# Pool and convolution mixer, two-choice expert feed-forward and final RMS normalization

A Trainium2 kernel in raw Bass, and a series of changes to it. Each change is traced through the code, then its result is given.

The kernel normalizes 1056 tokens in nine row tiles, runs pooling and convolution branches with gates, projects the result and adds the residual into `x1`. It then normalizes again, stores the rows to `H2`, computes router logits and gives every token two slots in a table `TAB` in HBM. For each of 32 experts per round `pool` gathers token rows into `X`, `pe` transposes and multiplies them with weights held in four rotating buffers, `act` and `dve` share the copies out of PSUM, and `pool` scatters `Y` to `YK`. At the end `sp` loads the two expert rows of each token into `yy`, `dve` adds them to `x1` with the weights `wts`, and a final RMS norm precedes the store. All buffers sit at fixed offsets, many of them sharing bytes over time, and explicit semaphores order the accesses between the engine programs.

## The inputs

The reference program's inputs, by name, type and shape:

~~~text
x_prompt: float32 [1, 1024, 1024]
x_sample: float32 [1, 32, 1024]
state_pool: float32 [1, 1, 15, 512]
state_conv: float32 [1, 1, 30, 512]
g_mix: float32 [1, 1024]
w_in: float32 [1, 1024, 3584]
w_pool_grp: float32 [1, 4, 128, 128]
pool_scale: float32 [1, 512]
w_pool_out: float32 [1, 512, 1024]
w_dw: float32 [1, 31, 512]
b_dw: float32 [1, 512]
ln_g: float32 [1, 512]
ln_b: float32 [1, 512]
w_conv_out: float32 [1, 512, 1024]
w_out: float32 [1, 1024, 1024]
g_ffn: float32 [1, 1024]
w_rg: float32 [1, 1024, 4]
b_rg: float32 [1, 4]
w_re: float32 [1, 1024, 32]
b_re: float32 [1, 32]
w_gate: float32 [1, 4, 8, 1024, 256]
w_up: float32 [1, 4, 8, 1024, 256]
w_down: float32 [1, 4, 8, 256, 1024]
g_final: float32 [1024]
~~~

## The kernel

This version passes the check below. Parts that the changes do not touch are left out, as marked.

~~~python
from contextlib import ExitStack
import concourse.bass as bass
from concourse import mybir
ACT = mybir.ActivationFunctionType
ALU = mybir.AluOpType
AX = mybir.AxisListType
F32 = mybir.dt.float32
F32R = mybir.dt.float32r
U32 = mybir.dt.uint32
I32 = mybir.dt.int32
P = 128
D = 1024
KD = D // P
SEQ = 1024
DEC = 32
T = SEQ + DEC
TILES = (T + P - 1) // P
LAST = T - (TILES - 1) * P
CH = T // 3
CHUNKS = 3
D_POOL = 512
D_CONV = 512
GR = D_POOL // P
PH = 15
CW = 31
HIST = CW - 1
UW = PH + SEQ + PH + DEC
VW = HIST + SEQ + HIST + DEC
CWID = SEQ + HIST + DEC
G = 4
E = 8
GE = G * E
F = 256
KF = F // P
NR = G + GE
PASSES = (T + P - 1) // P
SLOTS = PASSES * GE * P
NOWHERE = 1.0e6
WB = 4
RMS_EPS = 1e-6
LN_EPS = 1e-5
def build(nc, I, O):
    with ExitStack() as ctx:
        def sem(name):
            return ctx.enter_context(nc.semaphore(name))
        cursor = [16512]
        def region(nbytes):
            o = cursor[0]
            cursor[0] += (nbytes + 31) // 32 * 32
            assert cursor[0] <= 229344, cursor
            return o
        def at(name, shape, dt, offset):
            return nc.alloc_sbuf_tensor_at(name, shape, dt, offset=offset)
        def small(name, shape, dt=F32):
            n = 4
            for s in shape[1:]:
                n *= s
            return at(name, shape, dt, region(n))
        HT = KD * T
# ... lines 60 to 69 left out
        U = at("U", [P, GR, UW], F32, r_uv)
        V = at("V", [P, GR, VW], F32, r_uv + GR * UW * 4)
        C = at("C", [P, GR, CWID], F32, r_uv)
# ... lines 73 to 89 left out
        M = at("M", [P, KD, T], F32, r_m)
        x1 = at("x1", [P, TILES, D], F32, r_m)
        S = at("S", [P, 2, T], F32, r_s)
# ... lines 93 to 114 left out
        L = at("L", [P, TILES, NR], F32, r_w + 21792)
        squares2 = at("squares2", [P, D], F32, r_s + 4096)
        cur = [r_wo]
        def const(name, shape, dt=F32, start=None):
            if start is not None:
                cur[0] = start
            n = 4
            for v in shape[1:]:
                n *= v
            o = cur[0]
            cur[0] += (n + 31) // 32 * 32
            return at(name, shape, dt, o)
# ... lines 127 to 157 left out
        np_f = const("np_f", [P, 1])
        assert cur[0] <= r_w + 16384
        Ek = [const("Ek0", [P, TILES, G, E], start=r_s), const("Ek1", [P, TILES, G, E])]
        A = const("A", [P, TILES, GE])
        tmp32 = const("tmp32", [P, TILES, G, E])
        Acum = const("Acum", [P, TILES + 1, GE])
        tab = const("tab", [P, P, 2])
        assert cur[0] <= r_s + 8448
        w_off = [r_h, r_h + 24576, r_uv, r_yp]
        wgu = [at(f"wgu{u}", [P, KD, 2 * F], F32, w_off[u]) for u in range(WB)]
        wdn = [at(f"wdn{u}", [P, KF, D], F32, w_off[u] + 16384) for u in range(WB)]
        X = at("X", [P, 4, D], F32, r_h + 49152)
        Y = at("Y", [P, 2, D], F32, r_uv + 24576)
        XT = at("XT", [P, 2, KD, P], F32, r_yp + 24576)
        sg = at("sg", [P, 2, F], F32, r_w)
        act_ = at("act_", [P, 2, F], F32, r_w + 2048)
        AT = at("AT", [P, 2, KF, P], F32, r_w + 4096)
        yy = at("yy", [P, TILES, 2, D], F32, r_uv)
        assert r_uv + TILES * 2 * D * 4 <= r_w + 24576
        wts = const("wts", [P, TILES, 2], start=r_h + 65536)
        g_idx = const("g_idx", [P, GE])
        s_idx = const("s_idx", [P, GE])
        g_now = const("g_now", [P, 4], U32)
        s_now = const("s_now", [P, 2], U32)
        np_i = const("np_i", [P, 1], I32)
        assert cur[0] <= r_m
        g_fin_b = at("g_fin_b", [P, D], F32, r_wo)
        sq3 = at("sq3", [P, 2, D], F32, r_s)
        H2 = nc.dram_tensor("H2", (T, D), F32, kind="Internal").ap()
        TAB = nc.dram_tensor("TAB", (SLOTS, 2), F32, kind="Internal").ap()
        YK = nc.dram_tensor("YK", (2 * T, D), F32, kind="Internal").ap()
        ps = ctx.enter_context(nc.psum_tensor("ps", [P, 8, 512], F32))
# ... lines 190 to 237 left out
        s_xr = [sem("s_xr0"), sem("s_xr1")]
        s_res = sem("s_res")
        s_ti = sem("s_ti")
        s_rc = sem("s_rc")
        s_rb = sem("s_rb")
        s_sq2 = sem("s_sq2")
        s_std2 = sem("s_std2")
        s_rs2 = sem("s_rs2")
        s_h2 = sem("s_h2")
        s_h2st = [sem("s_h2st0"), sem("s_h2st1")]
        s_h2T = sem("s_h2T")
        s_h2c = sem("s_h2c")
        s_lg = sem("s_lg")
        s_rt = sem("s_rt")
        s_ra = sem("s_ra")
        s_re = sem("s_re")
        s_cum = sem("s_cum")
        s_rk = sem("s_rk")
        s_np = sem("s_np")
# ... lines 257 to 261 left out
        s_ix = sem("s_ix")
        s_tx = sem("s_tx")
        s_xtA = sem("s_xtA")
        s_xtD = sem("s_xtD")
# ... lines 266 to 274 left out
        s_f1 = sem("s_f1")
        s_tab0 = sem("s_tab0")
        s_sc = sem("s_sc")
        s_gfin = sem("s_gfin")
        s_fq = sem("s_fq")
        s_fs = sem("s_fs")
        s_fr = sem("s_fr")
        s_fa = sem("s_fa")
        s_fo = sem("s_fo")
        s_one = sem("s_one")
        s_tri = sem("s_tri")
        s_ct = sem("s_ct")
        s_wl = [sem(f"s_wl{u}") for u in range(WB)]
        s_xg = [sem(f"s_xg{u}") for u in range(4)]
        s_ys = [sem("s_ys0"), sem("s_ys1")]
        s_yy = [sem(f"s_yy{t}") for t in range(TILES)]
        s_fx = sem("s_fx")
        w_in_v = I["w_in"][0].rearrange("(k p) m -> p k m", p=P)
        xp = I["x_prompt"][0]
        block = ctx.enter_context(nc.Block())
        def x_rows(t):
            return (xp[t * P:(t + 1) * P, :], P) if t < TILES - 1 else (I["x_sample"][0], LAST)
        def wait(eng, s, v):
            if not isinstance(v, int) or v > 0:
                eng.wait_ge(s, v)
        def groups(eng, step, p):
            for u in range(WB):
                step(p, 0, u)
            with eng.Fori(1, GE // WB - 1) as i:
                for u in range(WB):
                    step(p, i, u)
            for u in range(WB):
                step(p, GE // WB - 1, u)
        def rounds(eng, one):
            one(0)
            eng.wait_ge(s_np, 1)
            n = eng.value_load(np_i[0:1, 0:1], min_val=1, max_val=PASSES)
            with eng.If(n > 1):
                with eng.Fori(1, n) as p:
                    one(p)
            return n
        def runs(c, hist):
            a, b = c * CH, (c + 1) * CH
            out = []
            if a < SEQ:
                e = min(b, SEQ)
                out.append((0, hist + a, e - a))
            if b > SEQ:
                s = max(a, SEQ)
                out.append((s - a, 2 * hist + s, b - s))
            return out
        NU, NV = GR, 2 * GR
        NG = NU + NV
        NB = NG + 1
        NC = NB + 2 * KD
        NP = NC + 2 * KD
        GATE_P = D_POOL + 2 * D_CONV
        GATE_C = GATE_P + D
        A_TAPS = 7
        B_TAPS = 3
# ... lines 335 to 337 left out
        LN_PIECES = [(0, 512), (512, 512), (SEQ + HIST, DEC)]
        C_RUNS = [(0, 0, SEQ), (SEQ + HIST, SEQ, DEC)]
        BIAS, LN_G, LN_B, SCALE = 0, GR, 2 * GR, 3 * GR
        @block.sync
        def _(sp):
# ... lines 343 to 357 left out
            def panel(n, s, col, src=w_in_v, K=KD):
                sp.wait_ge(s_wlo, n - 1)
                sp.dma_start(w_raw[:, s, 0:K], src[:, :, bass.ds(col, P)]).then_inc(s_w[s], 16)
# ... lines 361 to 380 left out
            def wo_quarter(h, q):
                n = 4 * h + q - 1
                sp.wait_ge(s_wolo, n)
                sp.dma_start(wo_raw[:], w_out_v[:, bass.ds(2 * q - 2, 2), h * 512:(h + 1) * 512]).then_inc(s_wo, 16)
# ... lines 385 to 392 left out
            sp.wait_ge(s_free[0], (NP + 1) // 2)
            sp.dma_start(g_ffn_b[:], I["g_ffn"][0].partition_broadcast(P)).then_inc(s_rc, 16)
            sp.dma_start(w_r[:, :, 0:G], I["w_rg"][0].rearrange("(p c) g -> p c g", p=P)).then_inc(s_rc, 16)
            sp.dma_start(w_r[:, :, G:NR], I["w_re"][0].rearrange("(p c) g -> p c g", p=P)).then_inc(s_rc, 16)
            sp.dma_start(b_r[:, 0:G], I["b_rg"][0].partition_broadcast(P)).then_inc(s_rc, 16)
            sp.dma_start(b_r[:, G:NR], I["b_re"][0].partition_broadcast(P)).then_inc(s_rc, 16)
            def h2_store(t):
                n = P if t < TILES - 1 else LAST
                sp.wait_ge(s_h2, t + 1)
                sp.dma_start(H2[t * P:t * P + n, :], h2[0:n, t % 2, :]).then_inc(s_h2st[t % 2], 16)
            def store(t):
                n = P if t < TILES - 1 else LAST
                dst = O["y_prompt"][0, t * P:(t + 1) * P, :] if t < TILES - 1 else O["y_sample"][0]
                sp.wait_ge(s_fo, t + 1)
                sp.dma_start(dst, x1[0:n, t, :]).then_inc(s_out, 16)
            gate_v = I["w_gate"][0].rearrange("g e (p c) f -> (g e) p c f", p=P)
            up_v = I["w_up"][0].rearrange("g e (p c) f -> (g e) p c f", p=P)
            down_v = I["w_down"][0].rearrange("g e (p c) d -> (g e) p c d", p=P)
            for n in range(2 * TILES):
# ... lines 412 to 415 left out
                sp.dma_start(xr[0:rows, n % 2, :], src[:, h * 512:(h + 1) * 512]).then_inc(s_xr[n % 2], 16)
                if h == 1 and t >= 2:
                    h2_store(t - 2)
            h2_store(TILES - 2)
            h2_store(TILES - 1)
            def load(e, it, u):
                wait(sp, s_down, it - WB + 1)
                for src, dst in ((gate_v, wgu[u][:, :, 0:F]), (up_v, wgu[u][:, :, F:2 * F]), (down_v, wdn[u][:])):
                    s1 = src[e] if isinstance(e, int) else src[bass.ds(e, 1)].rearrange("a p k f -> (a p) k f")
                    sp.dma_start(dst, s1).then_inc(s_wl[u], 16)
            sp.wait_ge(s_o, 2 * TILES)
            def tab_load(p):
                sp.wait_ge(s_tab0, 1)
                sp.wait_ge(s_tabw, 16 * 2 * TILES)
                wait(sp, s_tabT, p)
                if isinstance(p, int):
                    src = TAB[p * GE * P:(p + 1) * GE * P, :]
                else:
                    src = TAB[bass.ds(p * (GE * P), GE * P), :]
                sp.dma_start(tab[0:GE, :, :], src.rearrange("(e s) c -> e s c", s=P)).then_inc(s_tabl, 16)
            for u in range(WB):
                load(u, u, u)
            tab_load(0)
            sp.dma_start(g_fin_b[:], I["g_final"].partition_broadcast(P)).then_inc(s_gfin, 16)
            with sp.Fori(1, GE // WB) as i:
                for u in range(WB):
# ... lines 442 to 445 left out
                with sp.Fori(1, n_pass) as p:
                    tab_load(p)
                    with sp.Fori(0, GE // WB) as i:
                        for u in range(WB):
                            load(i * WB + u, p * GE + i * WB + u, u)
            for b in range(2):
                sp.wait_ge(s_ys[b], n_pass * (8 * GE))
            for t in range(TILES):
                n = P if t < TILES - 1 else LAST
                sp.dma_start(yy[0:n, t], YK.rearrange("(k t) d -> t k d", k=2)[t * P:t * P + n]).then_inc(s_yy[t], 16)
            for t in range(TILES):
                store(t)
            sp.wait_ge(s_out, 16 * TILES)
            sp.wait_ge(s_tail, 64)
        @block.gpsimd
        def _(pool):
            pool.memset(ident[:], 0.0).then_inc(s_zero, 1)
            pool.memset(tab_init[:], NOWHERE).then_inc(s_ti, 1)
            pool.wait_ge(s_zero, 1)
            pool.affine_select(out=ident[:], in_=ident[:], compare_op=ALU.not_equal, fill=1.0,
                               base=0, pattern=[[-1, P]], channel_multiplier=1).then_inc(s_ident, 1)
# ... lines 467 to 478 left out
            def link(op):
                done[0] += 1
                op.then_inc(s_pool, 1)
                pool.wait_ge(s_pool, done[0])
# ... lines 483 to 506 left out
            link(pool.tensor_copy(pay[:], pay_i[:]))
            pool.tensor_scalar(thr[:], io[:, 0:PASSES - 1], float(P), float(P), ALU.mult, ALU.add)
            pool.tensor_scalar(ebase[:], io[:], float(P), None, ALU.mult)
            link(pool.tensor_scalar(valid[:], pay[:, TILES - 1, 0, 0:1], float(T), None, ALU.is_lt))
            pool.wait_ge(s_var, len(LN_PIECES))
            pool.memset(ln_mean[:], 1.0).then_inc(s_one, 1)
            pool.wait_ge(s_o, 2 * TILES)
            pool.memset(X[:], 0.0).then_inc(s_ct, 1)
            pool.sem_inc(s_tri, 1)
            pool.wait_ge(s_slot, 1)
            pool.wait_ge(s_tabi, 16)
            for t in range(TILES):
                n = P if t < TILES - 1 else LAST
                for k in range(2):
                    pool.indirect_dma_start(out=TAB, out_offset=bass.IndirectOffsetOnAxis(ap=slot_u[0:n, t, k:k + 1], axis=0),
                                            in_=pay[0:n, t, k, :], in_offset=None).then_inc(s_tabw, 16)
            pool.wait_ge(s_h2st[0], 16 * ((TILES + 1) // 2))
            pool.wait_ge(s_h2st[1], 16 * (TILES // 2))
            pool.wait_ge(s_ct, 1)
            g_bound = pool.alloc_register("g_bound")
            s_bound = pool.alloc_register("s_bound")
            def gather(p, i, u):
                pool.wait_ge(s_gc, p * GE + i * WB + u + 1)
                pool.reg_add(g_bound, pool.zero_reg, T - 1)
                pool.indirect_dma_start(out=X[:, u, :], out_offset=None, in_=H2,
                                        in_offset=bass.IndirectOffsetOnAxis(ap=g_now[:, u:u + 1], axis=0),
                                        bounds_check=g_bound, oob_is_err=False).then_inc(s_xg[u], 16)
            def scatter(p, i, u):
                it, b = p * GE + i * WB + u, u % 2
                pool.wait_ge(s_yA, it + 1)
                pool.wait_ge(s_yD, it + 1)
                pool.reg_add(s_bound, pool.zero_reg, 2 * T - 1)
                pool.indirect_dma_start(out=YK, out_offset=bass.IndirectOffsetOnAxis(ap=s_now[:, b:b + 1], axis=0),
                                        in_=Y[:, b, :], in_offset=None,
                                        bounds_check=s_bound, oob_is_err=False).then_inc(s_ys[b], 16)
            def ahead(p, i, u):
                gather(p, i + (u + 3) // WB, (u + 3) % WB)
                scatter(p, i, u)
            def one(p):
                for u in range(3):
                    gather(p, 0, u)
                for u in range(WB):
                    ahead(p, 0, u)
                with pool.Fori(1, GE // WB - 1) as i:
                    for u in range(WB):
                        ahead(p, i, u)
                gather(p, GE // WB - 1, WB - 1)
                for u in range(WB):
                    scatter(p, GE // WB - 1, u)
            rounds(pool, one)
            pool.wait_ge(s_gfin, 16)
            for t in range(TILES):
                n = P if t < TILES - 1 else LAST
                pool.wait_ge(s_fx, t + 1)
                pool.tensor_tensor(x1[0:n, t, :], x1[0:n, t, :], g_fin_b[0:n, :], ALU.mult).then_inc(s_fo, 1)
        @block.scalar
        def _(act):
            def h_hi_copy(t):
                n = P if t < TILES - 1 else LAST
                act.wait_ge(s_xT, t + 1)
                b = 2 * (t % 3)
                for q in range(2):
                    src = ps[:, b + q, :].rearrange("p (k t) -> p k t", k=4)[:, :, 0:n]
                    a = act.activation(h_hi[:, 4 * q:4 * q + 4, t * P:t * P + n], src, ACT.Copy)
                a.then_inc(s_hhi, 1)
            act.wait_ge(s_eps, 1)
            for t in range(TILES):
                n = P if t < TILES - 1 else LAST
                act.wait_ge(s_x[t % 2], 16 * (t // 2 + 1))
                if t >= 1:
# ... lines 577 to 579 left out
                act.wait_ge(s_sq, t + 1)
                act.activation(rstd[0:n, t:t + 1], sumsq[0:n, t:t + 1], ACT.Sqrt, scale=1.0 / D, bias=eps_rms[0:n, :]).then_inc(s_std, 1)
                if t >= 1:
                    h_hi_copy(t - 1)
            h_hi_copy(TILES - 1)
            def split_hi(n, s, K=KD):
                act.wait_ge(s_w[s], 8 * (n - s) + 16)
                act.activation(w_hi[:, s, 0:K], w_raw[:, s, 0:K], ACT.Copy).then_inc(s_whi, 1)
            split_hi(0, 0)
            split_hi(1, 1)
# ... lines 590 to 619 left out
            def gate(n, jj, j, free0, last=False):
                act.wait_ge(s_free[0], free0)
                for c in range(CHUNKS):
                    act.wait_ge(s_mm, 3 * n + c + 1)
                    op = act.activation(S[:, jj, c * CH:(c + 1) * CH], ps[:, 3 + c, 0:CH], ACT.Sigmoid)
                op.then_inc(s_free[1], 1)
# ... lines 626 to 644 left out
            for g in range(GR):
# ... lines 646 to 651 left out
                act.wait_ge(s_silu, g + 1)
                act.activation(a_hi[:, g, :], S[:, g % 2, :], ACT.Copy).then_inc(s_ahi, 1)
            act.wait_ge(s_alo, GR)
            with act.Fori(0, KD // 2) as i:
# ... lines 656 to 663 left out
                act.wait_ge(s_wo, 16 * i + 16)
                act.activation(wo_hi[0][:, bass.ds(2 * i, 2), :], wo_raw[:], ACT.Copy).then_inc(s_wohi, 1)
            act.wait_ge(s_mm, 3 * NP)
            for k in range(KD):
                act.wait_ge(s_free[0], (NP - 1) // 2 - KD + k + 2)
                act.activation(h_hi[:, k, :], M[:, k, :], ACT.Copy).then_inc(s_mhi, 1)
            with act.Fori(0, 4) as q:
                act.wait_ge(s_wo, 16 * q + 80)
                act.activation(wo_hi[1][:, bass.ds(2 * q, 2), :], wo_raw[:], ACT.Copy).then_inc(s_wohi, 1)
            def h2_turned(t):
                n = P if t < TILES - 1 else LAST
                act.wait_ge(s_h2T, t + 1)
                wait(act, s_lg, t - 1)
                for q in range(2):
                    src = ps[:, 4 + q, :].rearrange("p (k t) -> p k t", k=4)[:, :, 0:n]
                    a = act.activation(h2T[:, t % 2, 4 * q:4 * q + 4, 0:n], src, ACT.Copy)
                a.then_inc(s_h2c, 1)
            for t in range(TILES):
                n = P if t < TILES - 1 else LAST
                act.wait_ge(s_res, TILES + t + 1)
                wait(act, s_sq2, t)
                act.activation(squares2[0:n, :], x1[0:n, t, :], ACT.Square, accum_out=sumsq[0:n, t:t + 1]).then_inc(s_sq2, 1)
                act.wait_ge(s_sq2, t + 1)
                act.activation(rstd[0:n, t:t + 1], sumsq[0:n, t:t + 1], ACT.Sqrt, scale=1.0 / D,
# ... lines 688 to 695 left out
            def x_turned(it, b):
                act.wait_ge(s_tx, it + 1)
                wait(act, s_gu, it - 1)
                act.activation(XT[:, b, 0:4, :], ps[:, 0, :], ACT.Copy).then_inc(s_xtA, 1)
            def y_out(it, b, half):
                act.wait_ge(s_down, it + 1)
                wait(act, s_ys[b], 16 * half)
                act.activation(Y[:, b, 0:512], ps[:, 5, :], ACT.Copy).then_inc(s_yA, 1)
            def step(p, i, u):
                it = p * GE + i * WB + u
                b = u % 2
                act.wait_ge(s_gu, it + 1)
                wait(act, s_act, it - 1)
                act.activation(sg[:, b, :], ps[:, 2 + b, 0:F], ACT.Silu).then_inc(s_sg, 1)
                if not (isinstance(i, int) and i == 0 and u == 0):
                    y_out(it - 1, 1 - b, p * (GE // 2) + 2 * i + (u - 1) // 2)
                if not (isinstance(i, int) and i == GE // WB - 1 and u == WB - 1):
                    x_turned(it + 1, 1 - b)
            def one(p):
                x_turned(p * GE, 0)
                groups(act, step, p)
                y_out(p * GE + GE - 1, 1, p * (GE // 2) + GE // 2 - 1)
            rounds(act, one)
            def scaled(t):
                n = P if t < TILES - 1 else LAST
                act.wait_ge(s_fr, t + 1)
                act.activation(x1[0:n, t, :], x1[0:n, t, :], ACT.Copy, scale=rstd[0:n, t:t + 1]).then_inc(s_fx, 1)
            for t in range(TILES):
                n = P if t < TILES - 1 else LAST
                act.wait_ge(s_fa, t + 1)
                wait(act, s_fq, t - 1)
                act.activation(sq3[0:n, t % 2, :], x1[0:n, t, :], ACT.Square, accum_out=sumsq[0:n, t:t + 1]).then_inc(s_fq, 1)
                act.wait_ge(s_fq, t + 1)
                act.activation(rstd[0:n, t:t + 1], sumsq[0:n, t:t + 1], ACT.Sqrt, scale=1.0 / D,
                               bias=eps_rms[0:n, :]).then_inc(s_fs, 1)
                if t >= 1:
                    scaled(t - 1)
            scaled(TILES - 1)
        @block.vector
        def _(dve):
            def h_lo_split(t):
                n = P if t < TILES - 1 else LAST
                dve.wait_ge(s_hhi, t + 1)
                b = 2 * (t % 3)
                for q in range(2):
                    src = ps[:, b + q, :].rearrange("p (k t) -> p k t", k=4)[:, :, 0:n]
                    d = dve.tensor_tensor(h_lo[:, 4 * q:4 * q + 4, t * P:t * P + n], src,
                                          h_hi[:, 4 * q:4 * q + 4, t * P:t * P + n].bitcast(F32), ALU.subtract)
                d.then_inc(s_hlo, 1)
            dve.wait_ge(s_const, 16)
            for t in range(TILES):
                n = P if t < TILES - 1 else LAST
                dve.wait_ge(s_std, t + 1)
                dve.reciprocal(rstd[0:n, t:t + 1], rstd[0:n, t:t + 1]).then_inc(s_rstd, 1)
                dve.wait_ge(s_rstd, t + 1)
                if t >= 2:
                    dve.wait_ge(s_xT, t - 1)
                dve.scalar_tensor_tensor(out=xn[0:n, t % 2, :], in0=xs[0:n, t % 2, :], scalar=rstd[0:n, t:t + 1],
                                         in1=g_mix_b[0:n, :], op0=ALU.mult, op1=ALU.mult).then_inc(s_xn, 1)
                if t >= 1:
                    h_lo_split(t - 1)
# ... lines 757 to 766 left out
            def split_lo(n, s, K=KD):
                dve.wait_ge(s_whi, n + 1)
                dve.tensor_tensor(w_lo[:, s, 0:K], w_raw[:, s, 0:K], w_hi[:, s, 0:K].bitcast(F32),
                                  ALU.subtract).then_inc(s_wlo, 1)
# ... lines 771 to 820 left out
            def taps(k0, k, base):
                for g in range(GR):
                    dve.wait_ge(s_conv, base + g + 1)
                    dve.scalar_tensor_tensor(out=C[:, g, :], in0=V[:, g, bass.ds(k0 + k, CWID)],
                                             scalar=w_dw[:, g, bass.ds(k0 + k, 1)], in1=C[:, g, :],
                                             op0=ALU.mult, op1=ALU.add).then_inc(s_conv, 1)
            with dve.Fori(0, KD // 2) as i:
                for jj in range(2):
# ... lines 829 to 841 left out
            for p, (a, w) in enumerate(LN_PIECES):
                def wide(ap):
                    return ap.unsqueeze(1).to_broadcast((P, GR, w))
# ... lines 845 to 848 left out
                dve.wait_ge(s_lrec, p + 1)
                dve.tensor_tensor(C[:, :, a:a + w], C[:, :, a:a + w], wide(ln_rstd[:, 0:w]), ALU.mult).then_inc(s_norm, 1)
            for g in range(GR):
                dve.wait_ge(s_ahi, g + 1)
                dve.tensor_tensor(a_lo[:, g, :], S[:, g % 2, :], a_hi[:, g, :].bitcast(F32), ALU.subtract).then_inc(s_alo, 1)
            with dve.Fori(0, KD // 2) as i:
                for jj in range(2):
# ... lines 856 to 860 left out
                    for c in range(CHUNKS):
                        dve.wait_ge(s_mm, 3 * (n + 1) + c + 1)
                        sc = S[:, jj:jj + 1, c * CH:(c + 1) * CH]
                        dve.tensor_tensor(sc, sc, ps[:, c:c + 1, 0:CH], ALU.mult).then_inc(s_sy, 1)
                    for c in range(CHUNKS):
                        sc = S[:, jj:jj + 1, c * CH:(c + 1) * CH]
# ... lines 867 to 881 left out
                                  ALU.subtract).then_inc(s_wolo, 1)
            def h2_tile(t):
                n = P if t < TILES - 1 else LAST
                dve.wait_ge(s_std2, t + 1)
                dve.reciprocal(rstd[0:n, t:t + 1], rstd[0:n, t:t + 1]).then_inc(s_rs2, 1)
                dve.wait_ge(s_rs2, t + 1)
                if t == 0:
                    dve.wait_ge(s_rc, 16 * 5)
                wait(dve, s_h2T, t - 1)
                wait(dve, s_h2st[t % 2], 16 * (t // 2))
                dve.scalar_tensor_tensor(out=h2[0:n, t % 2, :].rearrange("r (c p) -> r p c", c=KD),
                                         in0=x1[0:n, t, :].rearrange("r (p c) -> r p c", c=KD), scalar=rstd[0:n, t:t + 1],
                                         in1=g_ffn_b[0:n, :].rearrange("r (p c) -> r p c", c=KD),
                                         op0=ALU.mult, op1=ALU.mult).then_inc(s_h2, 1)
            for n in range(2 * TILES):
                h, t = divmod(n, TILES)
                rows = P if t < TILES - 1 else LAST
                dve.wait_ge(s_o, n + 1)
                dve.wait_ge(s_xr[n % 2], 16 * (n // 2 + 1))
                dve.tensor_tensor(x1[0:rows, t, h * 512:(h + 1) * 512], xr[0:rows, n % 2, :], ps[0:rows, n % 4, :],
                                  ALU.add).then_inc(s_res, 1)
                if h == 1 and t >= 1:
                    h2_tile(t - 1)
            h2_tile(TILES - 1)
            done = [0]
            def link(op):
                done[0] += 1
                op.then_inc(s_rt, 1)
                dve.wait_ge(s_rt, done[0])
            def b3(ap, n):
                return ap.unsqueeze(2).to_broadcast((P, TILES, n))
            def row(ap, n):
                return ap[:, 0:n].unsqueeze(1).to_broadcast((P, TILES, n))
            dve.wait_ge(s_lg, TILES)
            dve.wait_ge(s_tri, 1)
            link(dve.memset(L[:], 0.0))
            dve.memset(tab[:], 0.0).then_inc(s_tab0, 1)
            lview = ps[:, 6, 0:TILES * NR].rearrange("p (t r) -> p t r", r=NR)
            dve.tensor_tensor(L[:, 0:TILES - 1, :], lview[:, 0:TILES - 1, :],
# ... lines 921 to 924 left out
            def first_max(vals, best, eq, pick, n):
                link(dve.tensor_reduce(best[:], vals, AX.X, ALU.max))
                link(dve.tensor_tensor(eq[:], vals, b3(best[:], n), ALU.is_equal))
                link(dve.scalar_tensor_tensor(out=eq[:], in0=eq[:], scalar=-2.0 * n, in1=row(io, n),
                                              op0=ALU.mult, op1=ALU.add))
                link(dve.tensor_reduce(gmin[:], eq[:], AX.X, ALU.min))
                link(dve.tensor_tensor(pick[:], eq[:], b3(gmin[:], n), ALU.is_equal))
# ... lines 932 to 962 left out
            for k in range(2):
                link(dve.tensor_tensor(tmpf, flat[k], ranks, ALU.mult))
                link(dve.tensor_reduce(rank[:, :, k], tmpf, AX.X, ALU.add))
                link(dve.tensor_tensor(tmpf, flat[k], row(ebase, GE), ALU.mult))
                link(dve.tensor_reduce(eb[:, :, k], tmpf, AX.X, ALU.add))
            r18 = rank[:].rearrange("p t k -> p (t k)")
            link(dve.tensor_tensor(ge8[:], r18.unsqueeze(2).to_broadcast((P, 2 * TILES, PASSES - 1)),
                                   thr[:].unsqueeze(1).to_broadcast((P, 2 * TILES, PASSES - 1)), ALU.is_ge))
            link(dve.tensor_reduce(rnd[:].rearrange("p t k -> p (t k)"), ge8[:], AX.X, ALU.add))
            link(dve.scalar_tensor_tensor(out=slot_f[:], in0=rnd[:], scalar=float(GE * P - P), in1=rank[:],
                                          op0=ALU.mult, op1=ALU.add))
            dve.tensor_tensor(slot_u[:], slot_f[:], eb[:], ALU.add).then_inc(s_slot, 1)
            def x_turned(it, b):
                dve.wait_ge(s_tx, it + 1)
                wait(dve, s_gu, it - 1)
                dve.tensor_copy(XT[:, b, 4:8, :], ps[:, 1, :]).then_inc(s_xtD, 1)
            def column(ap, e):
                return ap[:, e:e + 1] if isinstance(e, int) else ap[:, bass.ds(e, 1)]
            def g_column(e, u):
                dve.tensor_copy(g_now[:, u:u + 1], column(g_idx, e)).then_inc(s_gc, 1)
            def y_out(it, b, half, e):
                dve.wait_ge(s_down, it + 1)
                wait(dve, s_ys[b], 16 * half)
                dve.tensor_copy(s_now[:, b:b + 1], column(s_idx, e))
                dve.tensor_copy(Y[:, b, 512:1024], ps[:, 6, :]).then_inc(s_yD, 1)
            def step(p, i, u):
                it = p * GE + i * WB + u
                b = u % 2
                if not (isinstance(i, int) and i == GE // WB - 1 and u > 0):
                    g_column(i * WB + u + 3, (u + 3) % WB)
                dve.wait_ge(s_sg, it + 1)
                wait(dve, s_ta, it - 1)
                dve.tensor_tensor(act_[:, b, :].rearrange("r (c p) -> r p c", c=KF),
                                  sg[:, b, :].rearrange("r (p c) -> r p c", c=KF),
                                  ps[:, 2 + b, F:2 * F].rearrange("r (p c) -> r p c", c=KF), ALU.mult).then_inc(s_act, 1)
                if not (isinstance(i, int) and i == 0 and u == 0):
                    y_out(it - 1, 1 - b, p * (GE // 2) + 2 * i + (u - 1) // 2, i * WB + u - 1)
                if not (isinstance(i, int) and i == GE // WB - 1 and u == WB - 1):
                    x_turned(it + 1, 1 - b)
                dve.wait_ge(s_ta, it + 1)
                wait(dve, s_down, it - 1)
                dve.tensor_copy(AT[:, b, :, :], ps[:, 4, 0:KF * P].rearrange("p (c t) -> p c t", c=KF)).then_inc(s_at, 1)
            def one(p):
# ... lines 1006 to 1009 left out
                dve.tensor_copy(g_idx[:], ps[:, 7, 0:GE])
                dve.tensor_copy(s_idx[:], ps[:, 7, P:P + GE]).then_inc(s_ix, 1)
                dve.wait_ge(s_ix, p + 1)
                for u in range(3):
                    g_column(u, u)
                x_turned(p * GE, 0)
                groups(dve, step, p)
                y_out(p * GE + GE - 1, 1, p * (GE // 2) + GE // 2 - 1, GE - 1)
            rounds(dve, one)
            def root(t):
                n = P if t < TILES - 1 else LAST
                dve.wait_ge(s_fs, t + 1)
                dve.reciprocal(rstd[0:n, t:t + 1], rstd[0:n, t:t + 1]).then_inc(s_fr, 1)
            for t in range(TILES):
                n = P if t < TILES - 1 else LAST
                dve.wait_ge(s_yy[t], 16)
                for k in range(2):
                    wait(dve, s_f1, t + k)
                    dve.scalar_tensor_tensor(out=x1[0:n, t, :], in0=yy[0:n, t, k, :], scalar=wts[0:n, t, k:k + 1],
                                             in1=x1[0:n, t, :], op0=ALU.mult, op1=ALU.add).then_inc((s_f1, s_fa)[k], 1)
                    if k == 0 and t >= 1:
                        root(t - 1)
            root(TILES - 1)
        @block.tensor
        def _(pe):
            pe.wait_ge(s_ident, 1)
            for t in range(TILES):
                n = P if t < TILES - 1 else LAST
                pe.wait_ge(s_xn, t + 1)
                if t >= 3:
                    pe.wait_ge(s_hlo, t - 2)
                for k in range(KD):
# ... lines 1042 to 1054 left out
            def product(bank, w, s, hi, lo, K, c):
                for k in range(K):
                    for q, (a, r) in enumerate(((w_hi, hi), (w_hi, lo), (w_lo, hi))):
                        m = pe.matmul(ps[:, bank, 0:CH], a[:, s, w + k, :], r[:, w + k, c * CH:(c + 1) * CH],
                                      start=(k == 0 and q == 0), stop=(k == K - 1 and q == 2))
                return m
            def panel(n, half, s, hi, lo, K):
                pe.wait_ge(s_whi, n + 1)
                pe.wait_ge(s_wlo, n + 1)
                if half is not None:
                    pe.wait_ge(s_free[s], half)
                for c in range(CHUNKS):
                    product(3 * s + c, 0, s, hi, lo, K, c).then_inc(s_mm, 1)
            def tails(src, n, starts):
                for q in range(2):
                    for g in range(GR):
                        m = pe.transpose(ps[0:n, 6 + q, g * P:(g + 1) * P], src[:, g, starts[q]:starts[q] + n], ident[:])
                m.then_inc(s_sT, 1)
# ... lines 1073 to 1117 left out
            def h2_turn(t):
                n = P if t < TILES - 1 else LAST
                pe.wait_ge(s_h2, t + 1)
                wait(pe, s_h2c, t)
                for c in range(KD):
                    m = pe.transpose(ps[:, 4 + c // 4, (c % 4) * P:(c % 4) * P + n], h2[0:n, t % 2, c * P:(c + 1) * P],
                                     ident[0:n, 0:n])
                m.then_inc(s_h2T, 1)
            def logits(t):
                n = P if t < TILES - 1 else LAST
                pe.wait_ge(s_h2c, t + 1)
                for c in range(KD):
                    m = pe.matmul(ps[0:n, 6, t * NR:(t + 1) * NR], h2T[:, t % 2, c, 0:n], w_r[:, c, :],
                                  start=(c == 0), stop=(c == KD - 1))
                m.then_inc(s_lg, 1)
            for n in range(2 * TILES):
# ... lines 1134 to 1139 left out
                for k in range(KD):
                    o = k * T + t * P
                    hi, lo = hT[:, o:o + P], hT[:, HT + o:HT + o + P]
                    for q, (a, w) in enumerate(((hi, wo_hi), (lo, wo_hi), (hi, wo_lo))):
                        m = pe.matmul(ps[:, n % 4, :], a, w[h][:, k, :], start=(k == 0 and q == 0),
                                      stop=(k == KD - 1 and q == 2))
                m.then_inc(s_o, 1)
                if h == 1 and t >= 1:
                    h2_turn(t - 1)
                if h == 1 and t >= 2:
                    logits(t - 2)
            logits(TILES - 2)
            h2_turn(TILES - 1)
            logits(TILES - 1)
            pe.wait_ge(s_cum, 1)
            pe.wait_ge(s_one, 1)
            aflat = A[:].rearrange("p t e -> p (t e)")
            pe.matmul(ps[:, 7, 0:TILES * GE], tri[:], aflat, start=True, stop=False)
            pe.matmul(ps[:, 7, 0:TILES * GE], ln_mean[:], Acum[:, 0:TILES, :].rearrange("p t e -> p (t e)"),
                      start=False, stop=True)
            pe.matmul(ps[:, 5, 0:GE], ln_mean[:], Acum[:, TILES, :], start=True, stop=True).then_inc(s_rk, 1)
            def x_turn(it, u, quarter):
                pe.wait_ge(s_xg[u], 16 * (quarter + 1))
                wait(pe, s_xtA, it)
                wait(pe, s_xtD, it)
                for c in range(KD):
                    m = pe.transpose(ps[:, c // 4, (c % 4) * P:(c % 4 + 1) * P], X[:, u, c * P:(c + 1) * P], ident[:])
                m.then_inc(s_tx, 1)
            def down(it, u):
                pe.wait_ge(s_at, it + 1)
                wait(pe, s_yA, it)
                wait(pe, s_yD, it)
                for h in range(2):
                    for c in range(KF):
                        m = pe.matmul(ps[:, 5 + h, :], AT[:, u % 2, c, :], wdn[u][:, c, h * 512:(h + 1) * 512],
                                      start=(c == 0), stop=(c == KF - 1))
                m.then_inc(s_down, 1)
            def step(p, i, u):
# ... lines 1178 to 1180 left out
                pe.wait_ge(s_xtD, it + 1)
                wait(pe, s_act, it - 1)
                pe.wait_ge(s_wl[u], 48 * (p * (GE // WB) + i + 1))
                for c in range(KD):
# ... lines 1185 to 1190 left out
                pe.wait_ge(s_act, it + 1)
                wait(pe, s_at, it)
                for c in range(KF):
                    m = pe.transpose(ps[:, 4, c * P:(c + 1) * P], act_[:, b, c * P:(c + 1) * P], ident[:])
                m.then_inc(s_ta, 1)
            def one(p):
                pe.wait_ge(s_tabl, 16 * (p + 1))
                if isinstance(p, int):
                    pe.wait_ge(s_slot, 1)
                else:
                    pe.wait_ge(s_ix, p)
                for q in range(2):
                    m = pe.transpose(ps[:, 7, q * P:(q + 1) * P], tab[:, :, q], ident[:])
                m.then_inc(s_tabT, 1)
                x_turn(p * GE, 0, p * (GE // WB))
                groups(pe, step, p)
                down(p * GE + GE - 1, WB - 1)
            rounds(pe, one)
_INS = ['x_prompt', 'x_sample', 'state_pool', 'state_conv', 'g_mix', 'w_in', 'w_pool_grp', 'pool_scale',
        'w_pool_out', 'w_dw', 'b_dw', 'ln_g', 'ln_b', 'w_conv_out', 'w_out', 'g_ffn', 'w_rg', 'b_rg', 'w_re',
        'b_re', 'w_gate', 'w_up', 'w_down', 'g_final']
_OUTS = [('y_prompt', (1, SEQ, D)), ('y_sample', (1, DEC, D)), ('new_pool_prompt', (1, 1, PH, D_POOL)),
         ('new_conv_prompt', (1, 1, HIST, D_CONV)), ('new_pool_sample', (1, 1, PH, D_POOL)),
         ('new_conv_sample', (1, 1, HIST, D_CONV))]
def kernel(**inputs):
# ... lines 1216 to 1220 left out
    for name in _INS:
        a = _np.ascontiguousarray(inputs[name])
        arrays[f"in_{name}"] = a
        ins[name] = nc.dram_tensor(f"in_{name}", a.shape, mybir.dt.from_np(a.dtype), kind="ExternalInput").ap()
    for name, shape in _OUTS:
        outs[name] = nc.dram_tensor(f"out_{name}", shape, F32, kind="ExternalOutput").ap()
# ... lines 1227 to 1230 left out
~~~

## The check

Each version is built for the chip and then run in the instruction-level simulator with its race detector on. The run must end, and the outputs must be finite and agree with the reference within bounds. A version can fail by a data race (a PSUM bank conflict among them), a semaphore race, a deadlock, NaN or inf, wrong values, a read of memory that it has not written, or a refusal by the build. The simulator fills memory that was never written with NaN and refuses most reads of bytes that still belong to an earlier tile.

## Change 1, to the kernel above

This one passes the check and is taken as given; later changes start from it.

~~~diff
--- before.py
+++ after.py
@@ -172,8 +172,7 @@
         sg = at("sg", [P, 2, F], F32, r_w)
         act_ = at("act_", [P, 2, F], F32, r_w + 2048)
         AT = at("AT", [P, 2, KF, P], F32, r_w + 4096)
-        yy = at("yy", [P, TILES, 2, D], F32, r_uv)
-        assert r_uv + TILES * 2 * D * 4 <= r_w + 24576
+        yy = at("yy", [P, 2, 2, D], F32, r_w + 8192)
         wts = const("wts", [P, TILES, 2], start=r_h + 65536)
         g_idx = const("g_idx", [P, GE])
         s_idx = const("s_idx", [P, GE])
@@ -287,8 +286,7 @@
         s_wl = [sem(f"s_wl{u}") for u in range(WB)]
         s_xg = [sem(f"s_xg{u}") for u in range(4)]
         s_ys = [sem("s_ys0"), sem("s_ys1")]
-        s_yy = [sem(f"s_yy{t}") for t in range(TILES)]
-        s_fx = sem("s_fx")
+        s_yy = [sem("s_yy0"), sem("s_yy1")]
         w_in_v = I["w_in"][0].rearrange("(k p) m -> p k m", p=P)
         xp = I["x_prompt"][0]
         block = ctx.enter_context(nc.Block())
@@ -425,7 +423,6 @@
                     sp.dma_start(dst, s1).then_inc(s_wl[u], 16)
             sp.wait_ge(s_o, 2 * TILES)
             def tab_load(p):
-                sp.wait_ge(s_tab0, 1)
                 sp.wait_ge(s_tabw, 16 * 2 * TILES)
                 wait(sp, s_tabT, p)
                 if isinstance(p, int):
@@ -452,9 +449,12 @@
                 sp.wait_ge(s_ys[b], n_pass * (8 * GE))
             for t in range(TILES):
                 n = P if t < TILES - 1 else LAST
-                sp.dma_start(yy[0:n, t], YK.rearrange("(k t) d -> t k d", k=2)[t * P:t * P + n]).then_inc(s_yy[t], 16)
-            for t in range(TILES):
-                store(t)
+                if t >= 2:
+                    sp.wait_ge(s_fa, t - 1)
+                sp.dma_start(yy[0:n, t % 2], YK.rearrange("(k t) d -> t k d", k=2)[t * P:t * P + n]).then_inc(s_yy[t % 2], 16)
+                if t >= 1:
+                    store(t - 1)
+            store(TILES - 1)
             sp.wait_ge(s_out, 16 * TILES)
             sp.wait_ge(s_tail, 64)
         @block.gpsimd
@@ -554,11 +554,6 @@
                 for u in range(WB):
                     scatter(p, GE // WB - 1, u)
             rounds(pool, one)
-            pool.wait_ge(s_gfin, 16)
-            for t in range(TILES):
-                n = P if t < TILES - 1 else LAST
-                pool.wait_ge(s_fx, t + 1)
-                pool.tensor_tensor(x1[0:n, t, :], x1[0:n, t, :], g_fin_b[0:n, :], ALU.mult).then_inc(s_fo, 1)
         @block.scalar
         def _(act):
             def h_hi_copy(t):
@@ -716,10 +711,6 @@
                 groups(act, step, p)
                 y_out(p * GE + GE - 1, 1, p * (GE // 2) + GE // 2 - 1)
             rounds(act, one)
-            def scaled(t):
-                n = P if t < TILES - 1 else LAST
-                act.wait_ge(s_fr, t + 1)
-                act.activation(x1[0:n, t, :], x1[0:n, t, :], ACT.Copy, scale=rstd[0:n, t:t + 1]).then_inc(s_fx, 1)
             for t in range(TILES):
                 n = P if t < TILES - 1 else LAST
                 act.wait_ge(s_fa, t + 1)
@@ -728,9 +719,6 @@
                 act.wait_ge(s_fq, t + 1)
                 act.activation(rstd[0:n, t:t + 1], sumsq[0:n, t:t + 1], ACT.Sqrt, scale=1.0 / D,
                                bias=eps_rms[0:n, :]).then_inc(s_fs, 1)
-                if t >= 1:
-                    scaled(t - 1)
-            scaled(TILES - 1)
         @block.vector
         def _(dve):
             def h_lo_split(t):
@@ -1016,20 +1004,24 @@
                 groups(dve, step, p)
                 y_out(p * GE + GE - 1, 1, p * (GE // 2) + GE // 2 - 1, GE - 1)
             rounds(dve, one)
-            def root(t):
+            def final(t):
                 n = P if t < TILES - 1 else LAST
                 dve.wait_ge(s_fs, t + 1)
                 dve.reciprocal(rstd[0:n, t:t + 1], rstd[0:n, t:t + 1]).then_inc(s_fr, 1)
+                dve.wait_ge(s_fr, t + 1)
+                dve.scalar_tensor_tensor(out=x1[0:n, t, :], in0=x1[0:n, t, :], scalar=rstd[0:n, t:t + 1],
+                                         in1=g_fin_b[0:n, :], op0=ALU.mult, op1=ALU.mult).then_inc(s_fo, 1)
+            dve.wait_ge(s_gfin, 16)
             for t in range(TILES):
                 n = P if t < TILES - 1 else LAST
-                dve.wait_ge(s_yy[t], 16)
+                dve.wait_ge(s_yy[t % 2], 16 * (t // 2 + 1))
                 for k in range(2):
                     wait(dve, s_f1, t + k)
-                    dve.scalar_tensor_tensor(out=x1[0:n, t, :], in0=yy[0:n, t, k, :], scalar=wts[0:n, t, k:k + 1],
+                    dve.scalar_tensor_tensor(out=x1[0:n, t, :], in0=yy[0:n, t % 2, k, :], scalar=wts[0:n, t, k:k + 1],
                                              in1=x1[0:n, t, :], op0=ALU.mult, op1=ALU.add).then_inc((s_f1, s_fa)[k], 1)
-                    if k == 0 and t >= 1:
-                        root(t - 1)
-            root(TILES - 1)
+                if t >= 1:
+                    final(t - 1)
+            final(TILES - 1)
         @block.tensor
         def _(pe):
             pe.wait_ge(s_ident, 1)
~~~

## Change 2, on top of change 1

~~~diff
--- before.py
+++ after.py
@@ -423,6 +423,7 @@
                     sp.dma_start(dst, s1).then_inc(s_wl[u], 16)
             sp.wait_ge(s_o, 2 * TILES)
             def tab_load(p):
+                sp.wait_ge(s_tab0, 1)
                 sp.wait_ge(s_tabw, 16 * 2 * TILES)
                 wait(sp, s_tabT, p)
                 if isinstance(p, int):
@@ -961,7 +962,7 @@
                                           op0=ALU.mult, op1=ALU.add))
             dve.tensor_tensor(slot_u[:], slot_f[:], eb[:], ALU.add).then_inc(s_slot, 1)
             def x_turned(it, b):
-                dve.wait_ge(s_tx, it + 1)
+                dve.wait_ge(s_tx, it + 1 + WB)
                 wait(dve, s_gu, it - 1)
                 dve.tensor_copy(XT[:, b, 4:8, :], ps[:, 1, :]).then_inc(s_xtD, 1)
             def column(ap, e):
@@ -1150,6 +1151,7 @@
             pe.matmul(ps[:, 7, 0:TILES * GE], ln_mean[:], Acum[:, 0:TILES, :].rearrange("p t e -> p (t e)"),
                       start=False, stop=True)
             pe.matmul(ps[:, 5, 0:GE], ln_mean[:], Acum[:, TILES, :], start=True, stop=True).then_inc(s_rk, 1)
+            pe.sem_inc(s_tx, WB)
             def x_turn(it, u, quarter):
                 pe.wait_ge(s_xg[u], 16 * (quarter + 1))
                 wait(pe, s_xtA, it)
~~~

The change adds `WB` to `s_tx` with a `pe.sem_inc` before the expert rounds, raises the `s_tx` wait in the `x_turned` of `dve` by `WB`, and adds an `s_tab0` wait to `tab_load`. Two things are to be checked: whether `dve` copies `ps` bank 1 only after that iteration's transposes, and whether `act` copies `ps` bank 0 only after that iteration's transposes.

`pe.sem_inc(s_tx, WB)` adds 4 once, and the last transpose of each `x_turn` adds 1. For `dve` the wait is `it + 1 + WB`, a value that `s_tx` reaches only when `it + 1` turns have ended. Its copy of `ps[:, 1, :]` therefore follows that iteration's transposes, and the next turn waits for `s_xtD`. Bank 1 is in order, and the `s_tab0` wait on `sp` plays no part here.

The `x_turned` of `act` still holds `act.wait_ge(s_tx, it + 1)`. In the first call `it` is 0, so it asks for 1, which the 4 from `pe.sem_inc` already satisfies; `wait(act, s_gu, it - 1)` has a negative count and is skipped. On the other side, the first `x_turn` waits for `s_xg[0]` at 16, while `wait(pe, s_xtA, it)` with 0 is skipped.

Nothing then orders the read of `ps[:, 0, :]` by `act` against the transposes that write bank 0 for `c` from 0 to 3. The Trainium skill, page "PSUM — Partial Sum Buffer", states that such a pair collides without arbitration. A copy taken early also fills `XT[:, 0, 0:4, :]` with old projection sums.

Verdict: it fails with a data race.

Result: the version failed with a data race.

~~~text
PsumBankConflict: PSUM bank conflict (core 0): PE WRITE(ps) and the earlier Activation READ(ps) both use PSUM bank 0, partitions 0-31, and nothing orders them: the earlier instruction is Activation instruction #246 and engine PE is only synchronized with Activation instructions through #245. Two engines may not access one 2048-byte PSUM bank within the same 32-partition quadrant at the same time, reads included and whether or not their bytes overlap (here partitions 0-127 on Activation and 0-127 on PE): the bank is one single-ported RAM per partition and the hardware does not arbitrate. On trn2 the NEFF runs to completion and NRT reports TRAINIUM_NC_ERROR_TYPE_PSUM_COLLISION (NRT_EXEC_COMPLETED_WITH_ERR, code 1004), a colliding read can return corrupted data and a colliding Activation or DVE write is mostly dropped; measured for every pairing of a PE write, an Activation read or write and a DVE read or write in one block, clean across quadrants and across banks. Order the two with a semaphore wait, or put them on different banks. (neuron-cc's scheduler fences such pairs, in a pass concourse does not run; Tile serializes the accesses to each PSUM bank.)
[cut]
~~~

## Change 3, on top of change 1

~~~diff
--- before.py
+++ after.py
@@ -172,7 +172,8 @@
         sg = at("sg", [P, 2, F], F32, r_w)
         act_ = at("act_", [P, 2, F], F32, r_w + 2048)
         AT = at("AT", [P, 2, KF, P], F32, r_w + 4096)
-        yy = at("yy", [P, 2, 2, D], F32, r_w + 8192)
+        yy = at("yy", [P, TILES, 2, D], F32, r_uv)
+        assert r_uv + TILES * 2 * D * 4 <= r_w + 24576
         wts = const("wts", [P, TILES, 2], start=r_h + 65536)
         g_idx = const("g_idx", [P, GE])
         s_idx = const("s_idx", [P, GE])
@@ -423,6 +424,7 @@
                     sp.dma_start(dst, s1).then_inc(s_wl[u], 16)
             sp.wait_ge(s_o, 2 * TILES)
             def tab_load(p):
+                sp.wait_ge(s_tab0, 1)
                 sp.wait_ge(s_tabw, 16 * 2 * TILES)
                 wait(sp, s_tabT, p)
                 if isinstance(p, int):
~~~

The change places `yy` at `r_uv` with room for `TILES` tiles, keeps its `t % 2` indexing and two `s_yy` semaphores, and adds an `s_tab0` wait to `tab_load`. Two things are to be checked: whether every access to the buffers sharing those bytes, such as `wgu[2]`, has ended before the first `yy` load, and whether the `s_fa` wait protects each reused `yy` slot.

Indexed by `t % 2`, `yy` uses two slots of 8192 bytes, from `r_uv` to `r_uv + 16384`. Those are exactly the bytes of `wgu[2]`; `wdn[2]` starts at `r_uv + 16384` and `Y` at `r_uv + 24576`. `pe` waits for `s_wl[u]` at 48 per load, the three DMAs of one expert, so each fill of `wgu[2]` has landed before use. `sp` itself reloads a weight buffer once `s_down` has counted its expert. Before the first `yy` load, `sp` waits for both `s_ys` at `n_pass * (8 * GE)`, 16 scatters of 16 per parity and pass. Each scatter waited for `s_yA` and `s_yD`, and those copies waited for `s_down`. Every expert has thus been counted, and `wgu[2]` is idle.

Load `t` waits for `s_fa` at `t - 1`. The `k = 1` add of tile `t - 2` gives that count, after waiting for `s_f1` from the `k = 0` add, so both reads of the slot have ended.

The added `s_tab0` wait needs only the `tab` memset on `dve`, which follows `s_lg` and `s_tri`; neither depends on anything `sp` issues after `tab_load(0)`.

Verdict: it passes the check.

Result: the version passed the check.

## Change 4, on top of change 1

~~~diff
--- before.py
+++ after.py
@@ -243,7 +243,7 @@
         s_std2 = sem("s_std2")
         s_rs2 = sem("s_rs2")
         s_h2 = sem("s_h2")
-        s_h2st = [sem("s_h2st0"), sem("s_h2st1")]
+        s_h2st = sem("s_h2st")
         s_h2T = sem("s_h2T")
         s_h2c = sem("s_h2c")
         s_lg = sem("s_lg")
@@ -397,7 +397,7 @@
             def h2_store(t):
                 n = P if t < TILES - 1 else LAST
                 sp.wait_ge(s_h2, t + 1)
-                sp.dma_start(H2[t * P:t * P + n, :], h2[0:n, t % 2, :]).then_inc(s_h2st[t % 2], 16)
+                sp.dma_start(H2[t * P:t * P + n, :], h2[0:n, t % 2, :]).then_inc(s_h2st, 16)
             def store(t):
                 n = P if t < TILES - 1 else LAST
                 dst = O["y_prompt"][0, t * P:(t + 1) * P, :] if t < TILES - 1 else O["y_sample"][0]
@@ -423,6 +423,7 @@
                     sp.dma_start(dst, s1).then_inc(s_wl[u], 16)
             sp.wait_ge(s_o, 2 * TILES)
             def tab_load(p):
+                sp.wait_ge(s_tab0, 1)
                 sp.wait_ge(s_tabw, 16 * 2 * TILES)
                 wait(sp, s_tabT, p)
                 if isinstance(p, int):
@@ -520,8 +521,7 @@
                 for k in range(2):
                     pool.indirect_dma_start(out=TAB, out_offset=bass.IndirectOffsetOnAxis(ap=slot_u[0:n, t, k:k + 1], axis=0),
                                             in_=pay[0:n, t, k, :], in_offset=None).then_inc(s_tabw, 16)
-            pool.wait_ge(s_h2st[0], 16 * ((TILES + 1) // 2))
-            pool.wait_ge(s_h2st[1], 16 * (TILES // 2))
+            pool.wait_ge(s_h2st, 16 * TILES)
             pool.wait_ge(s_ct, 1)
             g_bound = pool.alloc_register("g_bound")
             s_bound = pool.alloc_register("s_bound")
@@ -876,7 +876,7 @@
                 if t == 0:
                     dve.wait_ge(s_rc, 16 * 5)
                 wait(dve, s_h2T, t - 1)
-                wait(dve, s_h2st[t % 2], 16 * (t // 2))
+                wait(dve, s_h2st, 16 * (t - 1))
                 dve.scalar_tensor_tensor(out=h2[0:n, t % 2, :].rearrange("r (c p) -> r p c", c=KD),
                                          in0=x1[0:n, t, :].rearrange("r (p c) -> r p c", c=KD), scalar=rstd[0:n, t:t + 1],
                                          in1=g_ffn_b[0:n, :].rearrange("r (p c) -> r p c", c=KD),
~~~

The change replaces the two `s_h2st` semaphores with one that counts every `h2_store`, rewrites the waits in `h2_tile` and on `pool` to match, and adds an `s_tab0` wait to `tab_load`. Two things are to be checked: whether `pool` gathers from `H2` only after all stores have landed, and whether `s_h2st` at `16 * (t - 1)` means the store of tile `t - 2` has finished.

`pool` waits for `16 * TILES`, and nine stores add 16 each. Only the complete sum meets it, so every row of `H2` has landed before the first gather. The `s_tab0` wait asks for a memset that `dve` reaches without anything `sp` issues later.

In `h2_tile(8)`, `dve` waits for 16 * 7 and then overwrites slot 0, which `h2_store(6)` reads. `h2_store(7)` needs only `s_h2` at 8, which `h2_tile(7)` supplies, so it can be in flight too. Both stores are issued after the last `xr` load, so no `s_xr` wait of `dve` stands behind them.

The Trainium skill, page "DMA: Bandwidth & Descriptors", states that each engine a DMA uses, 16 for 128 partitions, posts its own increment and that two DMAs in flight on one semaphore can fill each other's count. Stores 0 to 5 give 96. Fifteen engines finishing store 6 and one of them also finishing store 7 give 96 + 15 + 1, the awaited value, while the sixteenth still reads slot 0. `dve` can then overwrite rows being stored, and rows of tile 6 in `H2` receive tile 8's values.

Verdict: it fails with a semaphore race.

Result: the version failed with a semaphore race.

~~~text
SemaphoreRace: DVE (I-3236) waits for semaphore $161 s_h2st >= 112, which can be met by SP (I-396) (incremented it to 112) and also by SP (I-398) (incremented it to 128): on hardware the wait may pass after either.
~~~
